# Kernel tail reworked: the last two token tiles combined on TensorE, with statistics, final norm and output store in halves; constant semaphores merged and warm-up matmul counts changed

A Trainium2 kernel in raw Bass, reviewed for correctness before it was run.

## The reference

~~~python
import math
import jax, jax.numpy as jnp
from jax import lax
import numpy as np
D_MODEL = 1024
BATCH = 1
SEQ = 512
DEPTH = 1
CHUNK = 64
SSD_HEADS = 8
SSD_HEAD_DIM = 64
SSD_WIDTH = SSD_HEADS * SSD_HEAD_DIM
SSD_GROUPS = 2
SSD_STATE = 128
CONV_WIDTH = 4
XBC_WIDTH = SSD_WIDTH + 2 * SSD_GROUPS * SSD_STATE
HGRN_HEADS = 4
HGRN_HEAD_DIM = 128
HGRN_WIDTH = HGRN_HEADS * HGRN_HEAD_DIM
HGRN_BLOCK = 32
MIX_WIDTH = SSD_WIDTH + HGRN_WIDTH
IN_WIDTH = SSD_WIDTH + XBC_WIDTH + SSD_HEADS + 4 * HGRN_WIDTH
N_EXPERT_GROUPS = 4
EXPERTS_PER_GROUP = 4
N_EXPERTS = N_EXPERT_GROUPS * EXPERTS_PER_GROUP
TOP_K = 2
EXPERT_DIM = 256
EPS = 1e-6
kernel_name = "hymba_ssd_hgrn2_hmoe_trunk"
def rmsnorm(x, w):
    xf = x.astype(jnp.float32)
    y = xf * lax.rsqrt(jnp.mean(xf * xf, axis=-1, keepdims=True) + EPS)
    return (y * w.astype(jnp.float32)).astype(x.dtype)
def causal_depthwise_conv(u, w, b):
    s = u.shape[1]
    up = jnp.pad(u, ((0, 0), (CONV_WIDTH - 1, 0), (0, 0)))
    out = b
    for k in range(CONV_WIDTH):
        out = out + w[k] * up[:, k:k + s]
    return out
def ssd_mixer(z, xbc, dt_raw, conv_w, conv_b, dt_bias, a_log, d_skip, norm_w):
    f32 = jnp.float32
    bsz, s, _ = z.shape
    nc = s // CHUNK
    hpg = SSD_HEADS // SSD_GROUPS
    xbc = jax.nn.silu(causal_depthwise_conv(xbc, conv_w, conv_b))
    xs, bm, cm = jnp.split(xbc, [SSD_WIDTH, SSD_WIDTH + SSD_GROUPS * SSD_STATE], axis=-1)
    xs = xs.astype(f32).reshape(bsz, nc, CHUNK, SSD_GROUPS, hpg, SSD_HEAD_DIM)
    bm = bm.astype(f32).reshape(bsz, nc, CHUNK, SSD_GROUPS, SSD_STATE)
    cm = cm.astype(f32).reshape(bsz, nc, CHUNK, SSD_GROUPS, SSD_STATE)
    dt = jax.nn.softplus(dt_raw.astype(f32) + dt_bias.astype(f32)).reshape(bsz, nc, CHUNK, SSD_GROUPS, hpg)
    a = -jnp.exp(a_log.astype(f32)).reshape(SSD_GROUPS, hpg)
    cum = jnp.cumsum(dt * a, axis=2)
    causal = jnp.tril(jnp.ones((CHUNK, CHUNK), dtype=bool))[None, None, :, :, None, None]
    seg = cum[:, :, :, None] - cum[:, :, None]
    decay = jnp.exp(jnp.where(causal, seg, -jnp.inf))
    cb = jnp.einsum('bctgn,bcsgn->bctsg', cm, bm)
    scores = cb[..., None] * decay * dt[:, :, None]
    y_intra = jnp.einsum('bctsgh,bcsghp->bctghp', scores, xs)
    decay_end = jnp.exp(cum[:, :, -1:] - cum) * dt
    states = jnp.einsum('bcsgn,bcsghp->bcghpn', bm, xs * decay_end[..., None])
    chunk_decay = jnp.exp(cum[:, :, -1])
    def step(h, inp):
        dec, st = inp
        return dec[..., None, None] * h + st, h
    h0 = jnp.zeros((bsz, SSD_GROUPS, hpg, SSD_HEAD_DIM, SSD_STATE), f32)
    _, h_prev = lax.scan(step, h0, (jnp.moveaxis(chunk_decay, 1, 0), jnp.moveaxis(states, 1, 0)))
    h_prev = jnp.moveaxis(h_prev, 0, 1)
    y_inter = jnp.einsum('bctgn,bcghpn->bctghp', cm, h_prev) * jnp.exp(cum)[..., None]
    y = y_intra + y_inter + d_skip.astype(f32).reshape(SSD_GROUPS, hpg)[..., None] * xs
    y = y.reshape(bsz, s, SSD_WIDTH) * jax.nn.silu(z.astype(f32))
    y = y.reshape(bsz, s, SSD_GROUPS, SSD_WIDTH // SSD_GROUPS)
    y = rmsnorm(y, norm_w.reshape(SSD_GROUPS, SSD_WIDTH // SSD_GROUPS))
    return y.reshape(bsz, s, SSD_WIDTH).astype(z.dtype)
def hgrn2_mixer(q, f_logit, i_in, g, lb, norm_w):
    f32 = jnp.float32
    bsz, s, _ = q.shape
    nb = s // HGRN_BLOCK
    shp = (bsz, nb, HGRN_BLOCK, HGRN_HEADS, HGRN_HEAD_DIM)
    forget = lb.astype(f32) + (1.0 - lb.astype(f32)) * jax.nn.sigmoid(f_logit.astype(f32))
    log_f = jnp.log(forget).reshape(shp)
    k = (1.0 - forget).reshape(shp)
    qf = q.astype(f32).reshape(shp)
    v = i_in.astype(f32).reshape(shp)
    b = jnp.cumsum(log_f, axis=2)
    b_ref = b[:, :, HGRN_BLOCK // 2:HGRN_BLOCK // 2 + 1]
    qs = qf * jnp.exp(b - b_ref)
    ks = k * jnp.exp(b_ref - b)
    causal = jnp.tril(jnp.ones((HGRN_BLOCK, HGRN_BLOCK), dtype=bool))
    scores = jnp.where(causal, jnp.einsum('bnthk,bnshk->bnhts', qs, ks), 0.0)
    o_intra = jnp.einsum('bnhts,bnshv->bnthv', scores, v)
    q_dec = qf * jnp.exp(b)
    k_end = k * jnp.exp(b[:, :, -1:] - b)
    blk_decay = jnp.exp(b[:, :, -1])
    def step(state, inp):
        qd, ke, vv, dec = inp
        o = jnp.einsum('bthk,bhkv->bthv', qd, state)
        state = dec[..., None] * state + jnp.einsum('bshk,bshv->bhkv', ke, vv)
        return state, o
    s0 = jnp.zeros((bsz, HGRN_HEADS, HGRN_HEAD_DIM, HGRN_HEAD_DIM), f32)
    _, o_inter = lax.scan(step, s0, (jnp.moveaxis(q_dec, 1, 0), jnp.moveaxis(k_end, 1, 0),
                                     jnp.moveaxis(v, 1, 0), jnp.moveaxis(blk_decay, 1, 0)))
    o = (o_intra + jnp.moveaxis(o_inter, 0, 1)).reshape(bsz, s, HGRN_HEADS, HGRN_HEAD_DIM)
    o = rmsnorm(o, norm_w.reshape(HGRN_HEADS, HGRN_HEAD_DIM)).reshape(bsz, s, HGRN_WIDTH)
    return (o * jax.nn.silu(g.astype(f32))).astype(q.dtype)
def hier_moe(h, router_group, router_expert, w_gate, w_up, w_down):
    f32 = jnp.float32
    bsz, s, d = h.shape
    t = h.reshape(-1, d)
    p_group = jax.nn.softmax((t @ router_group).astype(f32), axis=-1)
    g_idx = jnp.argmax(p_group, axis=-1)
    g_w = jnp.max(p_group, axis=-1)
    logits = (t @ router_expert).astype(f32).reshape(-1, N_EXPERT_GROUPS, EXPERTS_PER_GROUP)
    in_group = jnp.take_along_axis(logits, g_idx[:, None, None], axis=1)[:, 0]
    top_w, top_i = lax.top_k(jax.nn.softmax(in_group, axis=-1), TOP_K)
    top_w = top_w / jnp.sum(top_w, axis=-1, keepdims=True)
    expert_id = g_idx[:, None] * EXPERTS_PER_GROUP + top_i
    combine = jnp.sum(jax.nn.one_hot(expert_id, N_EXPERTS, dtype=f32)
                      * (g_w[:, None] * top_w)[..., None], axis=1)
    def expert_step(acc, inp):
        wg, wu, wd, c = inp
        hid = jax.nn.silu(t @ wg) * (t @ wu)
        return acc + c[:, None].astype(t.dtype) * (hid @ wd), None
    y, _ = lax.scan(expert_step, jnp.zeros_like(t), (w_gate, w_up, w_down, combine.T))
    return y.reshape(bsz, s, d)
def setup_inputs(seed: int = 0) -> dict:
    key = jax.random.key(seed)
    ks = jax.random.split(key, 24)
    f32 = jnp.float32
    nrm = lambda k, shp, sc: jax.random.normal(k, shp, f32) * sc
    dt0 = jnp.exp(jax.random.uniform(ks[5], (DEPTH, SSD_HEADS), f32, math.log(1e-3), math.log(1e-1)))
    return {
        "x": nrm(ks[0], (BATCH, SEQ, D_MODEL), 1.0),
        "norm_mix_w": 1.0 + nrm(ks[1], (DEPTH, D_MODEL), 0.02),
        "w_in": nrm(ks[2], (DEPTH, D_MODEL, IN_WIDTH), D_MODEL ** -0.5),
        "conv_w": nrm(ks[3], (DEPTH, CONV_WIDTH, XBC_WIDTH), CONV_WIDTH ** -0.5),
        "conv_b": nrm(ks[4], (DEPTH, XBC_WIDTH), 0.02),
        "dt_bias": dt0 + jnp.log(-jnp.expm1(-dt0)),
        "a_log": jnp.log(jax.random.uniform(ks[6], (DEPTH, SSD_HEADS), f32, 1.0, 16.0)),
        "d_skip": 1.0 + nrm(ks[7], (DEPTH, SSD_HEADS), 0.1),
        "ssd_norm_w": 1.0 + nrm(ks[8], (DEPTH, SSD_WIDTH), 0.02),
        "hgrn_lb_logits": nrm(ks[9], (DEPTH, HGRN_WIDTH), 0.1),
        "hgrn_norm_w": 1.0 + nrm(ks[10], (DEPTH, HGRN_WIDTH), 0.02),
        "w_out": nrm(ks[11], (DEPTH, MIX_WIDTH, D_MODEL), MIX_WIDTH ** -0.5),
        "norm_ffn_w": 1.0 + nrm(ks[12], (DEPTH, D_MODEL), 0.02),
        "router_group": nrm(ks[13], (DEPTH, D_MODEL, N_EXPERT_GROUPS), D_MODEL ** -0.5),
        "router_expert": nrm(ks[14], (DEPTH, D_MODEL, N_EXPERTS), D_MODEL ** -0.5),
        "w_gate": nrm(ks[15], (DEPTH, N_EXPERTS, D_MODEL, EXPERT_DIM), D_MODEL ** -0.5),
        "w_up": nrm(ks[16], (DEPTH, N_EXPERTS, D_MODEL, EXPERT_DIM), D_MODEL ** -0.5),
        "w_down": nrm(ks[17], (DEPTH, N_EXPERTS, EXPERT_DIM, D_MODEL), EXPERT_DIM ** -0.5),
        "final_norm_w": 1.0 + nrm(ks[18], (D_MODEL,), 0.02),
    }
def reference(x, norm_mix_w, w_in, conv_w, conv_b, dt_bias, a_log, d_skip, ssd_norm_w,
              hgrn_lb_logits, hgrn_norm_w, w_out, norm_ffn_w, router_group, router_expert,
              w_gate, w_up, w_down, final_norm_w):
    p = jax.nn.softmax(hgrn_lb_logits.astype(jnp.float32), axis=0)
    lower_bounds = jnp.cumsum(p, axis=0) - p[0:1]
    splits = [SSD_WIDTH, SSD_WIDTH + XBC_WIDTH, SSD_WIDTH + XBC_WIDTH + SSD_HEADS]
    splits = splits + [splits[-1] + HGRN_WIDTH * j for j in (1, 2, 3)]
    for l in range(DEPTH):
        h = rmsnorm(x, norm_mix_w[l])
        proj = h @ w_in[l]
        z, xbc, dt_raw, hq, hf, hi, hg = jnp.split(proj, splits, axis=-1)
        y_ssd = ssd_mixer(z, xbc, dt_raw, conv_w[l], conv_b[l], dt_bias[l], a_log[l],
                          d_skip[l], ssd_norm_w[l])
        y_hgrn = hgrn2_mixer(hq, hf, hi, hg, lower_bounds[l], hgrn_norm_w[l])
        x = x + jnp.concatenate([y_ssd, y_hgrn], axis=-1) @ w_out[l]
        h = rmsnorm(x, norm_ffn_w[l])
        x = x + hier_moe(h, router_group[l], router_expert[l], w_gate[l], w_up[l], w_down[l])
    return rmsnorm(x, final_norm_w)
_drawn_inputs = setup_inputs
def setup_inputs(seed=0):
    import zlib
    import numpy as np
    out = dict(_drawn_inputs(seed))
    spreads = {}
    factors = {'ssd_norm_w': 3.103, 'hgrn_norm_w': 3.097, 'norm_ffn_w': 2.897, 'final_norm_w': 2.906}
    for name, (base, spread) in spreads.items():
        noise = np.random.default_rng([zlib.crc32(name.encode()), seed]).standard_normal(out[name].shape)
        drawn = base * np.exp(spread * noise) if base else spread * noise
        out[name] = __import__('jax').numpy.asarray(drawn.astype(out[name].dtype))
    for name, factor in factors.items():
        out[name] = (out[name] * factor).astype(out[name].dtype)
    return out
~~~

## The kernel before

This version passed the check below.

Parts that the change does not touch are left out, as marked.

~~~python
from contextlib import ExitStack
import concourse.bass as bass
from concourse import mybir
ALU = mybir.AluOpType
ACT = mybir.ActivationFunctionType
AX_X = mybir.AxisListType.X
F32 = mybir.dt.float32
F32R = mybir.dt.float32r
BF16 = mybir.dt.bfloat16
F16 = mybir.dt.float16
I32 = mybir.dt.int32
U32 = mybir.dt.uint32
P = 128
UNIT = 2048
EPS = 1e-6
BLK = 32
NEG = -1e30
NO_SLOT = 2048
LN_TERMS = (13, 11, 9, 7, 5, 3)
class Chain:
    def __init__(self, eng, sem):
        self.eng, self.sem, self.n = eng, sem, 0
# ... lines 23 to 31 left out
def trunk(nc, x, x_first, w_units, w_dt, conv_w, conv_b, dt_bias, a_log, d_skip, ssd_norm_w, hgrn_lb_logits,
          hgrn_norm_w, norm_ffn_w, w_cols, w_router, w_gate_up, w_down, final_norm_w, out):
    _, T, D = x.shape
    TT = T // P
    KD = D // P
    CONV = conv_w.shape[1]
    SH = dt_bias.shape[1]
    SW = ssd_norm_w.shape[1]
    XBC = conv_w.shape[2]
    SP = SW // SH
    HW = hgrn_norm_w.shape[1]
    HH = HW // P
    GS = 2
    HPG = SH // GS
    GW = SW // GS
    MT = (SW + HW) // P
    NE = w_gate_up.shape[0]
    G = w_router.shape[1] // KD - NE
    EG = NE // G
    FE = w_gate_up.shape[3] // KD
    assert T == 512 and D == 1024 and XBC == SW + 2 * GS * P and HPG * P == 512 and FE == 256
    UC = UNIT // KD
# ... lines 54 to 83 left out
    U = unit_no
# ... lines 85 to 98 left out
    CONSTS = 6
    RAW = 3
    SPL = 2
    WSETS = 3
    A_SETS = 4
    HGB = 4
    HROW = D + 4
    NL = G + NE
    YB = 2
    STEPS = 4
    WARM = 10
    KS = KD // STEPS
    with ExitStack() as ctx:
        def sb(name, shape, dt=F32):
            return ctx.enter_context(nc.sbuf_tensor(name, shape, dt))
        def sem(name):
            return ctx.enter_context(nc.semaphore(name))
# ... lines 116 to 122 left out
        X = Xf[:, 0:TT * D].rearrange("p (t n) -> p t n", t=TT)
# ... lines 124 to 152 left out
        STEP = KS * (T + UC)
        FIRST = 4 * TT * HW
# ... lines 155 to 164 left out
        W = HH * P
# ... lines 166 to 180 left out
        S = part(W)
# ... lines 182 to 185 left out
        E = arena[:, conv0:conv0 + SH * P]
        xdt = arena[:, conv0 + 1024:conv0 + 1536]
        xw = arena[:, conv0 + 1536:conv0 + 2048]
        NC = TT * SH
# ... lines 190 to 229 left out
        r4 = part(6 * TT * 4).rearrange("p (i t n) -> p i t n", i=6, t=TT)
        r1 = part(20 * TT).rearrange("p (i t) -> p i t", i=20)
        tf = part(2 * TT).rearrange("p (c t) -> p c t", c=2)
        r16 = part(6 * TT * NE).rearrange("p (i t n) -> p i t n", i=6, t=TT)
        slot = part(2 * TT).rearrange("p (c t) -> p c t", c=2)
        mb = part(TT * NE // 2).bitcast(BF16).rearrange("p (t n) -> p t n", t=TT)
        before = part(P // 2).bitcast(BF16)
        onesb = part(P // 2).bitcast(BF16)
        gix = part(NE).bitcast(I32)
        six = part(NE).bitcast(I32)
        rnd = part(4)
        rounds = part(1).bitcast(I32)
        early = [raw[:, 1, 0:D], raw[:, 1, D:2 * D], arena[:, 0:D], arena[:, D:2 * D]]
        late = [arena[:, a:a + D] for a in range(8 * D, 12 * D, D)]
        assert ofs[0] <= 22528
        wch, wcl = acth[:, 0:UNIT], actl[:, 0:UNIT]
        def down_high(e):
            return wh[:, 0, :] if e == NE - 1 else wch
        def down_low(e):
            return wl[:, 0, :] if e == NE - 1 else wcl
        def hidden_high(e):
            return turn2[:, 0, :] if e == NE - 1 else hidh[:, :]
        def hidden_low(e):
            return turn2[:, 1, :] if e == NE - 1 else hidl[:, :]
        gth = [acth[:, UNIT + b * D:UNIT + (b + 1) * D] for b in range(2)]
        gtl = [actl[:, UNIT + b * D:UNIT + (b + 1) * D] for b in range(2)]
        bank = [ctx.enter_context(nc.psum_tensor(f"bank{i}", [P, 512], F32)) for i in range(8)]
        x_in = [sem(f"x_in{i}") for i in range(STEPS)]
        row_in = [sem(f"row_in{i}") for i in range(TT)]
        first_h = sem("first_h")
        first_l = sem("first_l")
        late_ok = sem("late_ok")
        diag_ok = sem("diag_ok")
        r_mm = sem("r_mm")
        f_sg = sem("f_sg")
        cv_u = sem("cv_u")
        const_in = sem("const_in")
        dtw_in = sem("dtw_in")
        raw_in = [sem(f"raw_in{i}") for i in range(RAW)]
        xres_in = sem("xres_in")
        out_st = sem("out_st")
        pool_step = sem("pool_step")
        dve_step = sem("dve_step")
        act_step = sem("act_step")
        const_ok = sem("const_ok")
        ones_ok = sem("ones_ok")
        std_ok = sem("std_ok")
        tr_ok = sem("tr_ok")
        ah_ok = sem("ah_ok")
        al_ok = sem("al_ok")
        cols_t = sem("cols_t")
        hc_ok = sem("hc_ok")
        wh_ok = sem("wh_ok")
        wl_ok = sem("wl_ok")
        wlp_ok = sem("wlp_ok")
        grp = sem("grp")
        ev_act = sem("ev_act")
        ev_dve = sem("ev_dve")
# ... lines 288 to 315 left out
        gt_th = sem("gt_th")
        ss_mm = sem("ss_mm")
        ss_exp = sem("ss_exp")
        ss_m = sem("ss_m")
        ss_y = sem("ss_y")
        ss_h = sem("ss_h")
        ss_ev = sem("ss_ev")
        hs_ok = sem("hs_ok")
        yz_ok = sem("yz_ok")
        yg_ok = sem("yg_ok")
        mixw_in = sem("mixw_in")
        gw_ok = sem("gw_ok")
        eps_ok = sem("eps_ok")
        lb_exp = sem("lb_exp")
        lg_c = sem("lg_c")
        ffw_in = sem("ffw_in")
        h2_st = sem("h2_st")
        rt_in = sem("rt_in")
        moe_mem = sem("moe_mem")
        h2_ok = sem("h2_ok")
        lg_mm = sem("lg_mm")
        sq_ok = sem("sq_ok")
        rs_ok = sem("rs_ok")
        rtw_ok = sem("rtw_ok")
        rth_ok = sem("rth_ok")
# ... lines 341 to 370 left out
        hid_ok = sem("hid_ok")
        hid_tr = sem("hid_tr")
        hh_ok = sem("hh_ok")
        hl_ok = sem("hl_ok")
        dn = sem("dn")
        y0_ok = sem("y0_ok")
        y1_ok = sem("y1_ok")
        next_ok = sem("next_ok")
        pool_tick = sem("pool_tick")
        res_ok = sem("res_ok")
        fsd_ok = sem("fsd_ok")
        fin_ok = sem("fin_ok")
        ra_in = [sem(f"ra_in{b}") for b in range(A_SETS)]
        rb_in, rc_in = ([sem(f"{n}{b}") for b in range(WSETS)] for n in ("rb_in", "rc_in"))
        gat_in = [sem(f"gat_in{j}") for j in range(HGB)]
        sca_out = [sem(f"sca_out{j}") for j in range(YB)]
        early_in = sem("early_in")
        segw_ok = sem("segw_ok")
        early_ok = sem("early_ok")
        six_v = sem("six_v")
        six_mm = sem("six_mm")
        six_ok = sem("six_ok")
        h2_dram = nc.dram_tensor("h2_dram", (T, HROW), F32, kind="Internal").ap()
        pairs_dram = nc.dram_tensor("pairs_dram", (2 * T, D), F32, kind="Internal").ap()
        AHEAD_DVE = ((gl_ok, 2), (hl_ok, 1), (hid_ok, 1))
        CAP = 112
        MOST = (T + CAP - 1) // CAP
        PERM = [(e % G) * EG + e // G for e in range(NE)]
        PER_Y = NE // YB
        def later_rounds(eng, body):
            eng.wait_ge(routed, 1)
            n = eng.value_load(rounds[0:1, 0:1], min_val=1, max_val=MOST)
# ... lines 403 to 425 left out
        def _(sp):
# ... lines 427 to 431 left out
            for tt in range(TT):
                sp.dma_start(xrow[:, tt, :], x[0, tt * P:(tt + 1) * P, :]).then_inc(row_in[tt], 16)
            n = 0
            for dst, src in (
# ... lines 436 to 445 left out
            for u in range(2, n_front):
                if u == n_in:
                    sp.wait_ge(cv_u, XBC // P)
                    sp.dma_start(bc[:, 0:SW], ssd_norm_w[0:1, :].broadcast_to([P, SW])).then_inc(mixw_in, 16)
                    sp.dma_start(bc[:, SW:SW + HW], hgrn_norm_w[0:1, :].broadcast_to([P, HW])).then_inc(mixw_in, 16)
                if u > RAW:
                    split_by(sp, u - RAW)
# ... lines 453 to 455 left out
            sp.wait_ge(yg_ok, TT)
            sp.dma_start(bc[:, :], norm_ffn_w[0:1, :].broadcast_to([P, D])).then_inc(ffw_in, 16)
            sp.dma_start(wcol, w_cols).then_inc(rt_in, 16)
            sp.dma_start(rt[:, :, :].rearrange("p k n -> p (k n)"), w_router).then_inc(rt_in, 16)
# ... lines 460 to 463 left out
            def load_c(e):
                sp.dma_start(raw_c[e % WSETS], w_down[PERM[e]]).then_inc(rc_in[e % WSETS], 16)
            def sp_round(r, base, first_round=False):
                for e in range(WSETS if first_round else 0, NE + 1):
                    if e < NE and not (first_round and e < A_SETS):
# ... lines 469 to 476 left out
                    if e < NE:
                        if e == 0:
                            sp.wait_ge(early_ok, r * TT)
                        else:
                            sp.wait_ge(wlb_ok, (base + max(e - WSETS + 1, 0)) * 2)
                        load_b(e)
            def load_early(rows_done, first_round=False):
                for j in range(YB):
                    sp.wait_ge(sca_out[j], rows_done)
# ... lines 486 to 488 left out
                for tt in range(TT):
                    sp.dma_start(early[tt], pairs_dram[tt * P:(tt + 1) * P, :]).then_inc(early_in, 16)
            def sp_later(r, base):
                sp_round(r, base)
# ... lines 493 to 504 left out
            load_c(2)
            sp.wait_ge(gat_in[0], 16)
            load_a(3)
            sp_round(0, 0, True)
            sp.wait_ge(h2_ok, 2 * (n_front - n_in))
            sp.dma_start(bc[:, :], final_norm_w[None, :].broadcast_to([P, D])).then_inc(ffw_in, 16)
            load_early((NE - G) // YB * 16, True)
            n = later_rounds(sp, sp_later)
            for j in range(YB):
                sp.wait_ge(sca_out[j], n * (16 * PER_Y))
            for tt in range(TT):
                sp.dma_start(late[tt], pairs_dram[T + tt * P:T + (tt + 1) * P, :]).then_inc(row_in[tt], 16)
            for tt in range(TT):
                sp.wait_ge(fin_ok, tt + 1)
                sp.dma_start(out[0, tt * P:(tt + 1) * P, :], late[tt]).then_inc(out_st, 16)
            sp.wait_ge(out_st, 16 * TT)
        @block.gpsimd
        def _(pool):
            ch = Chain(pool, pool_step)
            gp = nc.gpsimd
            gp.memset(eps[:, 0:1], EPS)
            gp.memset(eps[:, 1:2], 4 * EPS).then_inc(eps_ok, 1)
            gp.memset(ones[:, :], 1.0).then_inc(ones_ok, 1)
            gp.memset(ident[:, :], 0.0)
            gp.memset(fold[:, :], 0.0)
            ch.link(gp.memset(upto[:, :], 1.0))
            gp.affine_select(out=ident[:, :], in_=ident[:, :], compare_op=ALU.not_equal, fill=1.0, base=0,
                             pattern=[[-1, P]], channel_multiplier=1)
            gp.affine_select(out=upto[:, :], in_=upto[:, :], compare_op=ALU.is_ge, fill=0.0, base=0,
                             pattern=[[1, P]], channel_multiplier=-1)
            ch.link(gp.affine_select(out=fold[:, :], in_=fold[:, :], compare_op=ALU.not_equal, fill=1.0, base=0,
                                     pattern=[[-1, SH]], channel_multiplier=1))
            gp.affine_select(out=fold[:, :], in_=fold[:, :], compare_op=ALU.not_equal, fill=1.0, base=-SH,
                             pattern=[[-1, SH]], channel_multiplier=1).then_inc(const_ok, 1)
            for s in range(STEPS):
                c = slice(s * UNIT // STEPS, (s + 1) * UNIT // STEPS)
# ... lines 541 to 548 left out
            def weigh_gate(n, j):
                pool.wait_ge(ev_dve, evacuated(unit_end[U["g"][n]] - 2 + j)[1])
                c, t2 = slice(n * UC, (n + 1) * UC), slice(2 * j, 2 * j + 2)
                gp.tensor_tensor(sg[:, t2, c], sg[:, t2, c],
                                 bc[:, SW + n * UC:SW + (n + 1) * UC].unsqueeze(1).broadcast_to([P, 2, UC]),
                                 ALU.mult).then_inc(gw_ok, 1)
            split_unit(1)
# ... lines 556 to 599 left out
            def gather(base, e, first_round):
# ... lines 601 to 608 left out
                gp.indirect_dma_start(hg[j][0:CAP, :], None, h2_dram,
                                      bass.IndirectOffsetOnAxis(ap=gix[0:CAP, PERM[e]:PERM[e] + 1], axis=0),
                                      bounds_check=T - 1, oob_is_err=False).then_inc(gat_in[j], 16)
            def split_a(step, e):
                b = e % A_SETS
# ... lines 614 to 620 left out
            def scatter(r, base, e):
# ... lines 622 to 627 left out
                gp.indirect_dma_start(pairs_dram, bass.IndirectOffsetOnAxis(ap=six[0:CAP, PERM[e]:PERM[e] + 1], axis=0),
                                      ysb[j][0:CAP, :], None, bounds_check=2 * T - 1, oob_is_err=False)\
                    .then_inc(sca_out[j], 16)
            def pool_round(r, base, first_round=False):
                if not first_round:
                    pool.wait_ge(tab_ok, r + 1)
# ... lines 634 to 650 left out
            pool_round(0, 0, True)
            later_rounds(pool, pool_round)
        def conv_at(jj):
            return cvx[:, jj % 2, :] if jj < 4 else bct[:, jj - 4, :]
# ... lines 655 to 657 left out
        def _(act):
# ... lines 659 to 661 left out
            def round_unit(u):
                act.wait_ge(raw_in[u % RAW], 16 * (u // RAW + (u % RAW > 0)))
                if u >= SPL:
                    act.wait_ge(grp, unit_end[u - SPL])
                sc.activation(wh[:, u % SPL, :], raw[:, u % RAW, :], ACT.Copy).then_inc(wh_ok, 1)
            def root(dst, sums, scale, e=0):
                return sc.activation(dst, sums, ACT.Sqrt, scale=scale, bias=eps[:, e:e + 1])
            def round_turned(done, tt, banks=None):
                for i in (2 * tt, 2 * tt + 1):
                    act.wait_ge(tr_ok, done - 2 * TT + i + 1)
                    half = i % 2
                    src = bank[i if banks is None else banks[half]]
                    dst = acth[:, :].rearrange("p (k t) -> p k t", k=KD)[:, 4 * half:4 * half + 4, tt * P:(tt + 1) * P]
                    sc.activation(dst, src[:, :].rearrange("p (k t) -> p k t", k=4), ACT.Copy).then_inc(ah_ok, 1)
            act.wait_ge(eps_ok, 1)
            root(hidh[:, 0:1], eps[:, 0:1], 1.0)
            turned = acth[:, :].rearrange("p (k t) -> p k t", k=KD)
            def round_input(k):
                sc.activation(turned[:, k, :], xt[k], ACT.Copy, scale=wmix[:, k:k + 1]).then_inc(ah_ok, 1)
            for s in range(STEPS):
                c = slice(s * UNIT // STEPS, (s + 1) * UNIT // STEPS)
                act.wait_ge(x_in[s], 16)
                round_input(2 * s)
                sc.activation(wh[:, 0, c], w_first[s], ACT.Copy).then_inc(first_h, 1)
                round_input(2 * s + 1)
            act.wait_ge(dtw_in, 16)
            sc.activation(dtwb[:, :, 0, :], dtw3, ACT.Copy).then_inc(dtw_h, 1)
            round_unit(1)
            for tt in range(TT):
                act.wait_ge(row_in[tt], 16)
                last = sc.activation(xrow[:, tt, :], xrow[:, tt, :], ACT.Square, accum_out=st[:, 0, tt:tt + 1])
            ch.link(last)
            root(st[:, 2, 0:TT], st[:, 0, 0:TT], 1.0 / D).then_inc(std_ok, 1)
            round_unit(2)
            g = gates = 0
            used_gate = []
            for what, n in order:
# ... lines 699 to 746 left out
                elif what == "dt_tokens":
                    act.wait_ge(dt_abs, 1)
                    sc.activation(sm[:, 9, 0:SH], bc8[:, 1, :], ACT.Exp)
                    sc.activation(sm[:, 2, :], sm[:, 1, :], ACT.Exp, scale=-1.0).then_inc(dt_exp, 1)
                elif what == "cum":
                    act.wait_ge(cum_ok, 1)
# ... lines 753 to 772 left out
                elif what == "hg_scores":
# ... lines 774 to 780 left out
                    sc.activation(dst[64:96, :, 96:128], src[64:96, :, 96:128], ACT.Copy)
                    sc.activation(ket, bank[2][:, :], ACT.Copy).then_inc(hg_sb, 1)
                elif what == "hg_out":
                    i = n
                    act.wait_ge(hg_o, i + 1)
                    if i >= 1:
                        act.wait_ge(hg_ev, i)
                    sc.activation(sq, bank[5][:, :], ACT.Square).then_inc(hg_sq, 1)
                elif what == "conv_t":
                    j = n
                    act.wait_ge(cv_t, j + 1)
                    src = bank[7 if j % 2 else 2][:, :].rearrange("p (t n) -> p t n", t=TT)
                    dst = xs[:, :, j * P:(j + 1) * P] if j < 4 else btok[:, :, (j - 4) * P:(j - 3) * P]
                    sc.activation(dst, src, ACT.Copy).then_inc(cv_ev, 1)
                elif what == "ssd_scores":
                    act.wait_ge(ss_mm, n + 1)
# ... lines 797 to 810 left out
                elif what == "roots":
                    act.wait_ge(hg_ev, TT)
                    root(st[:, 5, 0:16], st[:, 3, 0:16], 4.0 / P, 1)
                    root(st[:, 5, 16:16 + 3 * GS], st[:, 3, 16:16 + 3 * GS], 1.0 / GW, 1).then_inc(std_ok, 1)
                elif what == "turn":
                    round_turned(2 * TT, n, turn_banks[n])
                    if n == 1:
                        root(hidh[:, 0:1], eps[:, 0:1], 1.0)
            root(st[:, 5, 16 + 3 * GS:24], st[:, 3, 16 + 3 * GS:24], 1.0 / GW, 1).then_inc(std_ok, 1)
            round_turned(2 * TT, 2, turn_banks[2])
            round_turned(2 * TT, 3, turn_banks[3])
# ... lines 822 to 830 left out
            def turned_high(s):
                for n in (2 * s, 2 * s + 1):
                    act.wait_ge(tk_ok, n + 1)
                    if n >= 2:
                        act.wait_ge(rk_ok, n - 1)
                    sc.activation(turnh[n % 2], bank[2 + n % 4][:, 0:UC], ACT.Copy).then_inc(tkh_ok, 1)
            def store_rows(u):
                act.wait_ge(h2_ok, unit_end[u] - n_in_groups)
# ... lines 839 to 842 left out
            def round_a(r, e, which=(0, 1)):
                act.wait_ge(ra_in[e % A_SETS], set_uses(r, e, A_SETS) * 16)
                for c in halves(which):
                    sc.activation(wh[:, 0, c], raw_a[e % A_SETS][:, c], ACT.Copy).then_inc(wha_ok, 1)
            def round_b(r, e):
                act.wait_ge(rb_in[e % WSETS], set_uses(r, e, WSETS) * 16)
                for c in halves((0, 1)):
                    sc.activation(wh[:, 1, c], raw_b[e % WSETS][:, c], ACT.Copy).then_inc(whb_ok, 1)
            def round_c(r, base, e):
                if e == NE - 1:
# ... lines 853 to 856 left out
                for c in halves((0, 1)):
                    sc.activation(down_high(e)[:, c], raw_c[e % WSETS][:, c], ACT.Copy).then_inc(whc_ok, 1)
            act.wait_ge(rtw_ok, 1)
            sc.activation(rth[:, :, 0:NL], rtw, ACT.Copy).then_inc(rth_ok, 1)
            last_half = len(halves_out) - 1
            for s, (u, tp) in enumerate(halves_out):
# ... lines 863 to 875 left out
            act.wait_ge(rs_ok, 1)
            root(st[:, 5, 0:TT], st[:, 0, 0:TT], 1.0 / D).then_inc(std_ok, 1)
            store_rows(n_front - 1)
            act.wait_ge(rs_ok, 2)
# ... lines 880 to 885 left out
            act.wait_ge(e2_in, 1)
            sc.activation(r1[:, 4], r1[:, 5], ACT.Exp).then_inc(e2_ok, 1)
            ch.link(sc.activation(dec[:, 0, 0:1], ident[:, 0:1], ACT.Silu))
            def round_tokens(step, b):
                for h in range(2):
                    act.wait_ge(g_tr, step * 2 + (h + 1))
                    sc.activation(gth[b][:, h * 512:(h + 1) * 512], bank[2 + h][:, :], ACT.Copy).then_inc(gh_ok, 1)
            def silu(step, e):
                act.wait_ge(gu_b, step + 1)
                sc.activation(sil, bank[e % 2][:, 0:FE], ACT.Silu,
                              scale=hg[e % HGB][:, D:D + 1]).then_inc(sil_ok, 1)
            def round_hidden(step, e):
                act.wait_ge(hid_tr, step + 1)
                sc.activation(hidden_high(e), bank[4][:, 0:FE], ACT.Copy).then_inc(hh_ok, 1)
            def act_expert(r, base, e, first_round):
                step, b = base + e, e % 2
# ... lines 902 to 920 left out
                y_free(act, r, e, first_round)
                sc.activation(ysb[e % YB][:, 0:512], bank[5][:, :], ACT.Copy).then_inc(y0_ok, 1)
                act.wait_ge(dn, step * 2 + 4)
                sc.activation(ysb[e % YB][:, 512:1024], bank[6][:, :], ACT.Copy).then_inc(y1_ok, 1)
            def act_round(r, base, first_round=False):
                if not first_round:
                    act.wait_ge(dn, base * 2 + 2)
# ... lines 928 to 930 left out
                round_tokens(base, 0)
                act.wait_ge(gu_a, base + 1)
                round_a(r, 1, (0,))
                round_tokens(base + 1, 1)
                round_a(r, 1, (1,))
                silu(base, 0)
                round_b(r, 1)
                for e in range(NE):
                    act_expert(r, base, e, first_round)
            act.sem_inc(y0_ok, 1)
            act.sem_inc(y1_ok, 1)
            act_round(0, 0, True)
            later_rounds(act, act_round)
            ch.link(sc.activation(dec[:, 0, 0:1], ident[:, 0:1], ACT.Sqrt))
            for tt in range(TT):
                act.wait_ge(res_ok, tt + 1)
                ch.link(sc.activation(X[:, tt, :], late[tt], ACT.Square, accum_out=st[:, 0, tt:tt + 1]))
                root(st[:, 5, tt:tt + 1], st[:, 0, tt:tt + 1], 1.0 / D).then_inc(fsd_ok, 1)
        @block.vector
        def _(dve):
            ve = nc.vector
            ch = Chain(dve, dve_step)
            def rest_turned(done, tt, banks=None):
                for i in (2 * tt, 2 * tt + 1):
                    dve.wait_ge(ah_ok, done + i + 1)
                    half = i % 2
                    src = bank[i if banks is None else banks[half]]
                    ks = slice(4 * half, 4 * half + 4)
                    dst = actl[:, :].rearrange("p (k t) -> p k t", k=KD)[:, ks, tt * P:(tt + 1) * P]
                    hi = acth[:, :].rearrange("p (k t) -> p k t", k=KD)[:, ks, tt * P:(tt + 1) * P].bitcast(F32)
                    ve.tensor_tensor(dst, src[:, :].rearrange("p (k t) -> p k t", k=4), hi,
# ... lines 962 to 966 left out
            def hg_normed(tt):
                for hd in range(HH):
                    c = slice(SW + hd * P, SW + (hd + 1) * P)
                    ve.scalar_tensor_tensor(X[:, tt, c], X[:, tt, c], st[:, 1, tt * HH + hd:tt * HH + hd + 1],
                                            sg[:, tt, hd * P:(hd + 1) * P], ALU.mult, ALU.mult)
            def ssd_normed(tt):
                for gr in range(GS):
                    c = slice(gr * GW, (gr + 1) * GW)
                    ins = ve.scalar_tensor_tensor(X[:, tt, c], X[:, tt, c],
                                                  st[:, 1, 16 + tt * GS + gr:17 + tt * GS + gr],
                                                  bc[:, c], ALU.mult, ALU.mult)
                ins.then_inc(yg_ok, 1)
            for k in range(KD):
                dve.wait_ge(ah_ok, k + 1)
                t = slice(k * T, (k + 1) * T)
                ve.scalar_tensor_tensor(actl[:, t], xt[k], wmix[:, k:k + 1], acth[:, t].bitcast(F32), ALU.mult,
                                        ALU.subtract).then_inc(al_ok, 1)
            def spread():
                dve.wait_ge(std_ok, 1)
                ch.link(ve.reciprocal(rx[:, 0, :], st[:, 2, 0:TT]))
                ve.tensor_scalar(rx[:, 1, :], rx[:, 0, :], 0.5, None, ALU.mult)
                dve.wait_ge(const_ok, 1)
                ve.tensor_tensor(rdiag.rearrange("p (t n) -> p t n", t=TT),
                                 ident[:, :].unsqueeze(1).broadcast_to([P, TT, P]),
                                 rx[:, 0, :].unsqueeze(2).broadcast_to([P, TT, P]), ALU.mult).then_inc(diag_ok, 1)
                dve.wait_ge(r_mm, 1)
                ch.link(ve.tensor_copy(rbc, bank[6][:, :]))
            def place_cum(t):
                ve.tensor_tensor(segw[t].rearrange("p (h t) -> p h t", h=SH),
                                 pieces.unsqueeze(1).broadcast_to([3 * NC, SH, P]),
                                 own[:, t * SH:(t + 1) * SH].unsqueeze(2).broadcast_to([3 * NC, SH, P]),
                                 ALU.mult).then_inc(segw_ok, 1)
            g = gates = 0
            owed = None
            for what, n in order:
# ... lines 1002 to 1109 left out
                elif what == "hg_decays":
# ... lines 1111 to 1119 left out
                    NB = W // BLK
# ... lines 1121 to 1256 left out
            def weigh_rows(s):
# ... lines 1258 to 1260 left out
                ve.tensor_tensor(X[:, t2, c], xres[:, t2, c],
                                 bc[:, c].unsqueeze(1).broadcast_to([P, 2, UC]), ALU.mult).then_inc(h2_ok, 1)
            dve.wait_ge(xres_in, 16)
            add_residual(0)
# ... lines 1265 to 1290 left out
            dve.wait_ge(sq_ok, 1)
            ve.tensor_reduce(st[:, 0, 0:TT], ss, AX_X, ALU.add).then_inc(rs_ok, 1)
            weigh_rows(len(halves_out) - 1)
            dve.wait_ge(std_ok, 4)
            ve.reciprocal(rs[:, :, 0], st[:, 5, 0:TT]).then_inc(rs_ok, 1)
            dve.wait_ge(lg_mm, 1)
            dve.wait_ge(rs_ok, 2)
# ... lines 1298 to 1356 left out
            ch.link(ve.tensor_reduce(r1[:, 1:3], r4[:, 2:4], AX_X, ALU.add))
            ve.tensor_tensor(r1[:, 5], r1[:, 2], r1[:, 1], ALU.subtract).then_inc(e2_in, 1)
            ve.scalar_tensor_tensor(tf[:, 0], r1[:, 3], float(T), tokc[:, :, 0], ALU.mult, ALU.add)
            ch.link(ve.scalar_tensor_tensor(tf[:, 1], r1[:, 3], float(-T), tokc[:, :, 1], ALU.mult, ALU.add))
# ... lines 1361 to 1388 left out
            def dve_expert(r, base, e, first_round):
# ... lines 1390 to 1403 left out
                if e + 2 < NE:
                    split_b(step + 2, e + 2, 0)
                    split_b(step + 2, e + 2, 1)
            def dve_round(r, base, first_round=False):
                if not first_round:
                    for j in range(YB):
# ... lines 1410 to 1436 left out
                for tt in range(TT):
                    ve.scalar_tensor_tensor(early[tt], early[tt], r1[:, 10, tt:tt + 1], xres[:, tt, :], ALU.mult,
                                            ALU.add).then_inc(early_ok, 1)
            def gates():
                dve.wait_ge(ge_ok, 1)
                ch.link(ve.tensor_reduce(r1[:, 6], r4[:, 1], AX_X, ALU.add))
                dve.wait_ge(e2_ok, 1)
                ch.link(ve.tensor_scalar(r1[:, 7], r1[:, 4], 1.0, None, ALU.add))
                ch.link(ve.tensor_tensor(r1[:, 7], r1[:, 7], r1[:, 6], ALU.mult))
                ch.link(ve.reciprocal(r1[:, 8], r1[:, 7]))
                ch.link(ve.tensor_tensor(r1[:, 9], r1[:, 8], r1[:, 4], ALU.mult))
                ch.link(ve.tensor_scalar(r1[:, 12], r1[:, 3], -1.0, 1.0, ALU.mult, ALU.add))
                ve.tensor_tensor(r1[:, 13:15], r1[:, 8:10], r1[:, 12:13].broadcast_to([P, 2, TT]), ALU.mult)
                ch.link(ve.tensor_tensor(r1[:, 15:17], r1[:, 8:10], r1[:, 3:4].broadcast_to([P, 2, TT]), ALU.mult))
                ve.tensor_tensor(r1[:, 10], r1[:, 13], r1[:, 16], ALU.add)
                ch.link(ve.tensor_tensor(r1[:, 11], r1[:, 14], r1[:, 15], ALU.add))
            for freed, n in AHEAD_DVE:
                dve.sem_inc(freed, n)
            dve_round(0, 0, True)
            n = later_rounds(dve, dve_round)
            dve.wait_ge(early_ok, n * TT)
            dve.wait_ge(ffw_in, 32)
            def add_late(tt):
                dve.wait_ge(row_in[tt], 32)
                ve.scalar_tensor_tensor(late[tt], late[tt], r1[:, 11, tt:tt + 1], early[tt], ALU.mult,
                                        ALU.add).then_inc(res_ok, 1)
            def final_norm(tt):
                dve.wait_ge(fsd_ok, tt + 1)
                ch.link(ve.reciprocal(st[:, 1, tt:tt + 1], st[:, 5, tt:tt + 1]))
                ve.scalar_tensor_tensor(late[tt], late[tt], st[:, 1, tt:tt + 1], bc[:, :], ALU.mult,
                                        ALU.mult).then_inc(fin_ok, 1)
            add_late(0)
            for tt in range(1, TT):
                add_late(tt)
                final_norm(tt - 1)
            final_norm(TT - 1)
        @block.tensor
        def _(pe):
            te = nc.tensor
            ak = acth[:, :].rearrange("p (k t) -> p k t", k=KD)
            al = actl[:, :].rearrange("p (k t) -> p k t", k=KD)
            def keep_warm(n):
                for _ in range(n):
                    te.matmul(bank[1][:, 0:P], ones[:, :], upto[:, :], start=True, stop=True)
            pe.wait_ge(ones_ok, 1)
            for _ in range(WARM):
                te.matmul(bank[1][:, 0:P], ones[:, :], ones[:, :], start=True, stop=True)
            def products(acc_ap, terms):
                n = len(terms)
                for j, (a, b) in enumerate(terms):
                    ins = te.matmul(acc_ap, a, b, start=(j == 0), stop=(j == n - 1))
                return ins
            def turn_mixed(tt):
                pe.wait_ge(yg_ok, tt + 1)
                for half in range(2):
                    for k in range(4):
                        ins = te.transpose(bank[turn_banks[tt][half]][:, k * P:(k + 1) * P],
                                           X[:, tt, (4 * half + k) * P:(4 * half + k + 1) * P], ident[:, :])
                    ins.then_inc(tr_ok, 1)
            def unit(u, g, parts=(0, 1)):
# ... lines 1497 to 1523 left out
            def constant_columns():
                pe.wait_ge(const_in, 16 * CONSTS)
                te.transpose(bank[3][:, 0:44], rows[0:44, :], ident[0:44, 0:44]).then_inc(cols_t, 1)
            def spread_roots():
                pe.wait_ge(diag_ok, 1)
                te.matmul(bank[6][:, :], ones[:, :], rdiag, start=True, stop=True).then_inc(r_mm, 1)
            def dt_products():
                pe.wait_ge(dtw_l, 1)
# ... lines 1532 to 1803 left out
            def gate_up_a(r, step, e, b):
# ... lines 1805 to 1810 left out
                else:
                    wait_a(pe, r, e + 1)
                gate_up(b, 0, (2, 3), False, False).then_inc(gu_a, 1)
            def first_gate_up_a(r, step):
                uh = wh[:, 0, :].rearrange("p (k n) -> p k n", k=KD // 2)
# ... lines 1816 to 1829 left out
            def gate_up_b(step, b):
                pe.wait_ge(gl_ok, step * 2 + 4)
                pe.wait_ge(wlb_ok, step * 2 + 2)
                gate_up(b, 1, range(4), False, True).then_inc(gu_b, 1)
            def turn_hidden(step):
                pe.wait_ge(hid_ok, step + 2)
                pe.wait_ge(hl_ok, step + 1)
                for k in range(2):
                    ins = te.transpose(bank[4][:, k * P:(k + 1) * P], hid[:, k * P:(k + 1) * P], ident[:, :])
                ins.then_inc(hid_tr, 1)
            def pe_expert(r, base, e):
# ... lines 1841 to 1853 left out
                for h in range(2):
                    pe.wait_ge(y0_ok if h == 0 else y1_ok, step + 1)
                    terms = []
                    for k in range(2):
                        c, n = slice(k * P, (k + 1) * P), slice(h * 512, (h + 1) * 512)
                        hh, hl = hidden_high(e)[:, c], hidden_low(e)[:, c]
                        terms += [(hh, c3h[:, k, n]), (hh, c3l[:, k, n]), (hl, c3h[:, k, n])]
                    products(bank[5 + h][:, :], terms).then_inc(dn, 1)
                    if e == NE - 2 and h == 0:
                        turn_hidden(step + 1)
            def pe_round(r, base):
                find_all(r)
                keep_warm(8)
                find_targets(r)
                keep_warm(4)
                turn_tokens(r, base, 0)
                keep_warm(4)
                first_gate_up_a(r, base)
                turn_tokens(r, base, 1)
                gate_up_b(base, 0)
                for e in range(NE):
                    pe_expert(r, base, e)
            pe_round(0, 0)
            later_rounds(pe, pe_round)
_SENT = ["x", "x_first", "w_units", "w_dt", "conv_w", "conv_b", "dt_bias", "a_log", "d_skip", "ssd_norm_w",
         "hgrn_lb_logits", "hgrn_norm_w", "norm_ffn_w", "w_cols", "w_router", "w_gate_up", "w_down",
         "final_norm_w"]
def kernel(**inputs):
    import numpy as np
    import concourse.bacc as bacc
    from concourse.bass_utils import run_bass_kernel_spmd
    sent = {name: np.asarray(a) for name, a in inputs.items()}
    w_in, w_out = sent["w_in"][0], sent["w_out"][0]
    dt0 = sent["ssd_norm_w"].shape[1] + sent["conv_w"].shape[2]
    dt1 = dt0 + sent["dt_bias"].shape[1]
    kd = w_in.shape[0] // P
# ... lines 1890 to 1907 left out
    for name in _SENT:
        a = np.ascontiguousarray(sent[name])
        arrays[f"in_{name}_dram"] = a
        args.append(nc.dram_tensor(f"in_{name}_dram", a.shape, mybir.dt.from_np(a.dtype), kind="ExternalInput").ap())
    shape = np.shape(inputs["x"])
    args.append(nc.dram_tensor("out_0_dram", shape, F32, kind="ExternalOutput").ap())
# ... lines 1914 to 1917 left out
~~~

## The change

The change shortens the end of the kernel. For token tiles 2 and 3 the sum of the early part and the gated late part moves from VectorE to TensorE: an identity matmul places `early` in PSUM ahead of time, and a matmul with a diagonal of late gates adds `late` once its rows arrive. ScalarE squares each half straight from PSUM, VectorE normalises from PSUM, and the last tile is stored in two halves so that the store starts sooner. Extra dummy matmuls keep the PE clock up, and `ones_ok` and `eps_ok` are folded into `const_ok` to free two semaphores for `sum_mm` and `diag_in`.

~~~diff
--- before.py
+++ after.py
@@ -239,8 +239,9 @@
         six = part(NE).bitcast(I32)
         rnd = part(4)
         rounds = part(1).bitcast(I32)
         early = [raw[:, 1, 0:D], raw[:, 1, D:2 * D], arena[:, 0:D], arena[:, D:2 * D]]
+        late_diag = [gate[:, 0, i * P:(i + 1) * P] for i in range(2)]
         late = [arena[:, a:a + D] for a in range(8 * D, 12 * D, D)]
         assert ofs[0] <= 22528
         wch, wcl = acth[:, 0:UNIT], actl[:, 0:UNIT]
         def down_high(e):
@@ -271,9 +272,8 @@
         pool_step = sem("pool_step")
         dve_step = sem("dve_step")
         act_step = sem("act_step")
         const_ok = sem("const_ok")
-        ones_ok = sem("ones_ok")
         std_ok = sem("std_ok")
         tr_ok = sem("tr_ok")
         ah_ok = sem("ah_ok")
         al_ok = sem("al_ok")
@@ -324,9 +324,8 @@
         yz_ok = sem("yz_ok")
         yg_ok = sem("yg_ok")
         mixw_in = sem("mixw_in")
         gw_ok = sem("gw_ok")
-        eps_ok = sem("eps_ok")
         lb_exp = sem("lb_exp")
         lg_c = sem("lg_c")
         ffw_in = sem("ffw_in")
         h2_st = sem("h2_st")
@@ -379,8 +378,10 @@
         pool_tick = sem("pool_tick")
         res_ok = sem("res_ok")
         fsd_ok = sem("fsd_ok")
         fin_ok = sem("fin_ok")
+        sum_mm = sem("sum_mm")
+        diag_in = sem("diag_in")
         ra_in = [sem(f"ra_in{b}") for b in range(A_SETS)]
         rb_in, rc_in = ([sem(f"{n}{b}") for b in range(WSETS)] for n in ("rb_in", "rc_in"))
         gat_in = [sem(f"gat_in{j}") for j in range(HGB)]
         sca_out = [sem(f"sca_out{j}") for j in range(YB)]
@@ -513,19 +514,23 @@
             for j in range(YB):
                 sp.wait_ge(sca_out[j], n * (16 * PER_Y))
             for tt in range(TT):
                 sp.dma_start(late[tt], pairs_dram[T + tt * P:T + (tt + 1) * P, :]).then_inc(row_in[tt], 16)
-            for tt in range(TT):
+            for tt in range(TT - 1):
                 sp.wait_ge(fin_ok, tt + 1)
                 sp.dma_start(out[0, tt * P:(tt + 1) * P, :], late[tt]).then_inc(out_st, 16)
-            sp.wait_ge(out_st, 16 * TT)
+            for h in range(2):
+                c = slice(h * 512, (h + 1) * 512)
+                sp.wait_ge(fin_ok, TT + h)
+                sp.dma_start(out[0, (TT - 1) * P:TT * P, c], late[TT - 1][:, c]).then_inc(out_st, 16)
+            sp.wait_ge(out_st, 16 * (TT + 1))
         @block.gpsimd
         def _(pool):
             ch = Chain(pool, pool_step)
             gp = nc.gpsimd
             gp.memset(eps[:, 0:1], EPS)
-            gp.memset(eps[:, 1:2], 4 * EPS).then_inc(eps_ok, 1)
-            gp.memset(ones[:, :], 1.0).then_inc(ones_ok, 1)
+            gp.memset(eps[:, 1:2], 4 * EPS).then_inc(const_ok, 1)
+            gp.memset(ones[:, :], 1.0).then_inc(const_ok, 1)
             gp.memset(ident[:, :], 0.0)
             gp.memset(fold[:, :], 0.0)
             ch.link(gp.memset(upto[:, :], 1.0))
             gp.affine_select(out=ident[:, :], in_=ident[:, :], compare_op=ALU.not_equal, fill=1.0, base=0,
@@ -672,9 +677,9 @@
                     half = i % 2
                     src = bank[i if banks is None else banks[half]]
                     dst = acth[:, :].rearrange("p (k t) -> p k t", k=KD)[:, 4 * half:4 * half + 4, tt * P:(tt + 1) * P]
                     sc.activation(dst, src[:, :].rearrange("p (k t) -> p k t", k=4), ACT.Copy).then_inc(ah_ok, 1)
-            act.wait_ge(eps_ok, 1)
+            act.wait_ge(const_ok, 1)
             root(hidh[:, 0:1], eps[:, 0:1], 1.0)
             turned = acth[:, :].rearrange("p (k t) -> p k t", k=KD)
             def round_input(k):
                 sc.activation(turned[:, k, :], xt[k], ACT.Copy, scale=wmix[:, k:k + 1]).then_inc(ah_ok, 1)
@@ -939,14 +944,27 @@
                     act_expert(r, base, e, first_round)
             act.sem_inc(y0_ok, 1)
             act.sem_inc(y1_ok, 1)
             act_round(0, 0, True)
-            later_rounds(act, act_round)
+            n = later_rounds(act, act_round)
+            act.wait_ge(early_ok, n * TT)
+            for i in range(2):
+                sc.activation(late_diag[i], ident[:, :], ACT.Copy, scale=r1[:, 11, 2 + i:3 + i]).then_inc(diag_in, 1)
             ch.link(sc.activation(dec[:, 0, 0:1], ident[:, 0:1], ACT.Sqrt))
-            for tt in range(TT):
+            for tt in range(2):
                 act.wait_ge(res_ok, tt + 1)
                 ch.link(sc.activation(X[:, tt, :], late[tt], ACT.Square, accum_out=st[:, 0, tt:tt + 1]))
                 root(st[:, 5, tt:tt + 1], st[:, 0, tt:tt + 1], 1.0 / D).then_inc(fsd_ok, 1)
+            for tt in range(2, TT):
+                act.wait_ge(sum_mm, 2 * tt - 3)
+                ch.link(sc.activation(X[:, tt, 0:512], bank[2 * tt - 4][:, :], ACT.Square,
+                                      accum_out=st[:, 0, tt:tt + 1]))
+                sc.activation(st[:, 2, tt:tt + 1], st[:, 0, tt:tt + 1], ACT.Identity, scale=1.0 / D, bias=eps[:, 0:1])
+                act.wait_ge(sum_mm, 2 * tt - 2)
+                ch.link(sc.activation(X[:, tt, 512:1024], bank[2 * tt - 3][:, :], ACT.Square,
+                                      accum_out=st[:, 3, tt:tt + 1]))
+                sc.activation(st[:, 5, tt:tt + 1], st[:, 3, tt:tt + 1], ACT.Sqrt, scale=1.0 / D,
+                              bias=st[:, 2, tt:tt + 1]).then_inc(fsd_ok, 1)
         @block.vector
         def _(dve):
             ve = nc.vector
             ch = Chain(dve, dve_step)
@@ -984,9 +1002,9 @@
             def spread():
                 dve.wait_ge(std_ok, 1)
                 ch.link(ve.reciprocal(rx[:, 0, :], st[:, 2, 0:TT]))
                 ve.tensor_scalar(rx[:, 1, :], rx[:, 0, :], 0.5, None, ALU.mult)
-                dve.wait_ge(const_ok, 1)
+                dve.wait_ge(const_ok, 3)
                 ve.tensor_tensor(rdiag.rearrange("p (t n) -> p t n", t=TT),
                                  ident[:, :].unsqueeze(1).broadcast_to([P, TT, P]),
                                  rx[:, 0, :].unsqueeze(2).broadcast_to([P, TT, P]), ALU.mult).then_inc(diag_ok, 1)
                 dve.wait_ge(r_mm, 1)
@@ -1464,22 +1482,32 @@
                 dve.wait_ge(fsd_ok, tt + 1)
                 ch.link(ve.reciprocal(st[:, 1, tt:tt + 1], st[:, 5, tt:tt + 1]))
                 ve.scalar_tensor_tensor(late[tt], late[tt], st[:, 1, tt:tt + 1], bc[:, :], ALU.mult,
                                         ALU.mult).then_inc(fin_ok, 1)
+            def final_norm_halves(tt):
+                dve.wait_ge(fsd_ok, tt + 1)
+                ch.link(ve.reciprocal(st[:, 1, tt:tt + 1], st[:, 5, tt:tt + 1]))
+                for h in range(2):
+                    c = slice(h * 512, (h + 1) * 512)
+                    ins = ve.scalar_tensor_tensor(late[tt][:, c], bank[2 * tt - 4 + h][:, :], st[:, 1, tt:tt + 1],
+                                                  bc[:, c], ALU.mult, ALU.mult)
+                    if h == 1 or tt == TT - 1:
+                        ins.then_inc(fin_ok, 1)
             add_late(0)
-            for tt in range(1, TT):
-                add_late(tt)
-                final_norm(tt - 1)
-            final_norm(TT - 1)
+            add_late(1)
+            final_norm(0)
+            final_norm(1)
+            final_norm_halves(2)
+            final_norm_halves(3)
         @block.tensor
         def _(pe):
             te = nc.tensor
             ak = acth[:, :].rearrange("p (k t) -> p k t", k=KD)
             al = actl[:, :].rearrange("p (k t) -> p k t", k=KD)
             def keep_warm(n):
                 for _ in range(n):
                     te.matmul(bank[1][:, 0:P], ones[:, :], upto[:, :], start=True, stop=True)
-            pe.wait_ge(ones_ok, 1)
+            pe.wait_ge(const_ok, 2)
             for _ in range(WARM):
                 te.matmul(bank[1][:, 0:P], ones[:, :], ones[:, :], start=True, stop=True)
             def products(acc_ap, terms):
                 n = len(terms)
@@ -1862,20 +1890,34 @@
                     if e == NE - 2 and h == 0:
                         turn_hidden(step + 1)
             def pe_round(r, base):
                 find_all(r)
-                keep_warm(8)
+                keep_warm(9)
                 find_targets(r)
-                keep_warm(4)
+                keep_warm(12)
                 turn_tokens(r, base, 0)
                 keep_warm(4)
                 first_gate_up_a(r, base)
                 turn_tokens(r, base, 1)
                 gate_up_b(base, 0)
                 for e in range(NE):
                     pe_expert(r, base, e)
             pe_round(0, 0)
-            later_rounds(pe, pe_round)
+            n = later_rounds(pe, pe_round)
+            keep_warm(8)
+            pe.wait_ge(early_ok, n * TT)
+            for tt in range(2, TT):
+                for h in range(2):
+                    te.matmul(bank[2 * tt - 4 + h][:, :], ident[:, :], early[tt][:, h * 512:(h + 1) * 512], start=True,
+                              stop=False)
+            for _ in range(20):
+                te.matmul(bank[7][:, 0:P], ones[:, :], upto[:, :], start=True, stop=True)
+            pe.wait_ge(diag_in, 2)
+            for tt in range(2, TT):
+                pe.wait_ge(row_in[tt], 32)
+                for h in range(2):
+                    te.matmul(bank[2 * tt - 4 + h][:, :], late_diag[tt - 2], late[tt][:, h * 512:(h + 1) * 512],
+                              start=False, stop=True).then_inc(sum_mm, 1)
 _SENT = ["x", "x_first", "w_units", "w_dt", "conv_w", "conv_b", "dt_bias", "a_log", "d_skip", "ssd_norm_w",
          "hgrn_lb_logits", "hgrn_norm_w", "norm_ffn_w", "w_cols", "w_router", "w_gate_up", "w_down",
          "final_norm_w"]
 def kernel(**inputs):
~~~

## The check

The check is the build for the chip, then a run in the instruction-level simulator with its race detector on. The run must end, and the outputs must be finite and agree with the reference within bounds. The ways it can end:

A. it passes
B. a data race: two accesses to the same memory (SBUF, PSUM or DRAM) that nothing orders, a PSUM bank conflict among them
C. a semaphore race: a wait that different increments can meet, or an increment or clear that is not ordered with a wait and can change what the wait sees
D. deadlock or hang: instructions wait on each other for ever, whether the build finds the cycle, the simulator stops, or the run times out
E. NaN or inf turns up in an output or on the way
F. wrong values: finite, but they differ from the reference by more than the check allows
G. a read of memory that was never written or still holds another tile's data, or an access out of bounds
H. the build refuses the kernel: no space, an operand or instruction that the hardware rules do not allow, or a check of the builder such as low-precision accumulation
I. the chip stops the program with an error

## The review, before the run

**Merged constants.** Pool now increments `const_ok` three times, in program order: after the second `eps` memset, after `ones`, and after the last `fold` select. ACT waits for 1 and reads `eps`. PE waits for 2 and reads `ones`. DVE's wait in `spread` moves from 1 to 3 for `ident`. All increments come from one engine, so each value has one meaning. A leftover `const_ok, 1` wait in an unshown part would now pass too early. The shown users of `ident` carry none, and the one visible wait was raised.

**Banks 0 to 3 at the tail.** `2 * tt - 4 + h` gives banks 0, 1 for tile 2 and banks 2, 3 for tile 3.
- Banks 0 and 1 held gate/up results. PE has passed `hid_ok` for the last expert, which follows both the SiLU read and the DVE read.
- Banks 2 and 3 held turned tokens. `gl_ok` and the `gh_ok` path cover their readers.
- `keep_warm(8)` writes bank 1 before the identity matmul, on the same engine. The 20 later warm matmuls go to bank 7, so no open group is cleared.
- ACT may still be copying from bank 5 or 6, which the tail does not touch.

**Accumulation.** Each bank gets one `start=True, stop=False` over 512 columns, then one `start=False, stop=True`. No other matmul enters that bank between them. As the Trainium skill's PSUM page says, the start flag clears the written bits of its own bank only, so four groups open in four banks are independent.

**`sum_mm`.** PE produces 1, 2 for tile 2 and 3, 4 for tile 3. ACT waits for `2 * tt - 3` and `2 * tt - 2`, which is 1, 2, 3, 4. Each Square follows the matmul that finishes its bank. DVE reads the bank only after `fsd_ok`, so ACT and DVE never share a bank at once.

**`late` overwritten in place.** PE reads `late[tt]` after `row_in[tt]` reaches 32. DVE writes it after `fsd_ok >= tt + 1`, which follows both matmuls through `sum_mm`. This is ordered.

**`early` and `r1[:, 11]`.** PE and ACT both wait for `early_ok` at `n * TT`. DVE already used this wait, and `later_rounds` already returns `n` to SP and DVE. The gates are linked in DVE before the tail. The index `2 + i` matches `late_diag[tt - 2]`, and a diagonal equals its transpose.

**Statistics.** The first half's sum becomes `sum/D + eps` in `st[:, 2, tt]`, which is then the bias of the Sqrt over the second half's sum. The accumulator reads are separated by `ch.link`. The Identity write precedes the linked Square on the same in-order engine, so the Sqrt sees it. The result is `sqrt((s0 + s1)/D + eps)`.

**Output counts.** `fin_ok` goes 1, 2, 3 for tiles 0 to 2 (tile 2 increments only at `h == 1`), then 4 and 5. SP waits for 1, 2, 3, then `TT + h` = 4, 5. Five stores make 80, which is `16 * (TT + 1)`. The two halves of the last tile are disjoint bytes.

**Deadlock.** ACT builds the diagonals before waiting for `res_ok`. DVE does both `add_late` calls before `final_norm(0)`. PE waits only for `diag_in`, `early_ok` and `row_in`. There is no cycle.

**Numerics and rules.** An fp32 matmul of N=512 is already used in `spread_roots`. Off-diagonal zeros multiply finite rows, because every pair row has been scattered before the late load. The DVE operation takes one PSUM input. The semaphore total is unchanged.

**Least trusted place:** `late_diag = [gate[:, 0, ...]]`. The declaration and aliases of `gate` are not shown, and ACT writes it before the last scatters are known to be done. Aliasing with `sil` or `hid` would be ordered, since the last expert's chain returns to ACT through `hid_tr` and `dn`. Aliasing with a scatter source would race. It must also be F32 with at least 256 columns, and its use as a front-phase gate buffer suggests that it is.

A 0.82, B 0.07, C 0.02, D 0.02, E 0.01, F 0.02, G 0.01, H 0.03, I 0.00

Forecast: A

## The result

The version passed the check. It also gave the right result on a Trainium2 chip.

## Which parts matter

Each of these was run through the same check:

- the change without its part at lines 943 to 949 (from `later_rounds(act, act_round)`) of the kernel before: deadlocked ("DeadlockException: Deadlock detected! / simulate(): machine quiescent with 17 timeline(s) still parked — deadlock: /   core 0 I-2690: parked on DeviceAcquire { device: Engine { engine: Activation, component: WAIT_STAGE }, role: OTHER, parts: DeviceParts { mask: 65535, mode: 0 } }")

## Why

**The handover of tiles 2 and 3.** The change takes two of the four `add_late` calls away from DVE, so `res_ok` now reaches 2. ACT matches this with `for tt in range(2):`, whose waits are 1 and 2. For tiles 2 and 3 it waits on `sum_mm` at `2 * tt - 3` and `2 * tt - 2`, which gives 1, 2, 3, 4. PE raises `sum_mm` once after each of its four accumulating matmuls. ACT raises `diag_in` twice and PE waits for 2.

The run with a part left out shows how tightly these counts fit. In it ACT keeps its old tail while every other engine has the new one.
- ACT's old loop waits for `res_ok` 3 on its third trip. DVE's code holds only `add_late(0)` and `add_late(1)`, so no third increment exists.
- ACT's third `fsd_ok` increment stands after that wait in ACT's code. DVE, after `final_norm(1)`, waits for `fsd_ok` 3 in `final_norm_halves(2)`.
- SP waits for `fin_ok` 3, which is raised inside `final_norm_halves(2)`.
- PE waits for `diag_in` 2, which nothing raises.

The simulator reported a deadlock with an instruction parked on the Activation engine's wait stage among the parked timelines. It does not name the semaphore, so the exact wait is read from the code.

**The open accumulation groups.** The four identity matmuls use `start=True, stop=False` on banks 0 to 3, one group in each bank. The 20 warm-up matmuls between opening and closing go to `bank[7]`. Sent through `keep_warm`, which writes bank 1 with `start=True`, they would have cleared the written bits of that bank. The second half of tile 2 would then have lost its `early` part or had it replaced (not run). `keep_warm(8)` is harmless to these groups because it precedes the identity matmuls on the same engine.

**Reuse of the banks.** The last expert uses bank 1, because `e % 2` is 1 for `e = 15`. `AHEAD_DVE` starts `hid_ok` at 1, and `turn_hidden` waits for `step + 2`, so PE passes it only after the last hidden tile exists. Banks 2 and 3 are covered by `pe.wait_ge(gl_ok, step * 2 + 4)`, with a head start of 2. At the tail ACT and DVE read a given bank in turn, because DVE waits for `fsd_ok`, which ACT raises after both of its squares.

**`late` and its stores.** PE reads `late[tt]` after `row_in[tt]` reaches 32. DVE overwrites it after `fsd_ok`, which follows both matmuls. Tile 2 raises `fin_ok` only at `h == 1`, so SP's store of the whole tile at 3 cannot start after half of it. The last tile raises 4 and 5, matched by `TT + h`. Five stores make 80, which is `16 * (TT + 1)`. An increment at both halves of tile 2 would have let SP read bytes that DVE was still writing (not run).

**Constants.** Pool raises `const_ok` in order for `eps`, `ones` and the selects, and the waits are 1, 2 and 3. Leaving DVE's wait at 1 would have let `ident` be read too early (not run).

**Statistics.** The first half's sum becomes `s0/D + eps` and is then the bias of the Sqrt over `s1/D`, so eps enters once.

**Not settled.** No run isolates the constants, the bank choice or the halved stores. Nothing shown says whether the checked input needed more than one routing round, or whether the new warm-up counts save time. The safety of `late_diag` inside `gate` rests on the passing race detector.

## On a chip

A simulator pass does not show that the added warm-up matmuls keep the PE clock up; the Trainium skill's page "TensorE: Matmul & The Clock Gate" says the clock depends on recent activity over a free-running window. The result is also right on a Trainium2 chip, but no timing is shown.

## The review in hindsight

The forecast was right. The deciding steps were the counts: `sum_mm` 1 to 4 against ACT's four waits, `fin_ok` 1 to 5 against SP's, and "Five stores make 80". Sending the warm matmuls to bank 7 and keeping one group per bank closed the PSUM question.

One real gap is the deadlock paragraph. It says "There is no cycle" from the order of the instructions, but it never counts `res_ok` (two increments, two waits) or `diag_in` (two increments, one wait for 2). The run with ACT's tail left out hung with no cycle needed: in the code, ACT's third `res_ok` wait and PE's `diag_in` wait simply have no increment to meet them. The remark that PE has passed `hid_ok` is true, but it leaves out the head start of 1 and the wait of `step + 2` that make it so.

The least trusted place, `late_diag` inside `gate`, gave no fault in the check or on the chip.

## What to carry to other kernels

When work moves from one engine to another, recount every semaphore on the old path as well as the new one: a wait whose increment has gone hangs without any cycle, as the run with ACT's old tail did. When matmuls are placed between the opening and the closing of an accumulation group, check that none of them starts a group in the same PSUM bank, since on trn2 the start flag clears the written bits of the whole bank in the quadrants it writes (the Trainium skill, "PSUM — Partial Sum Buffer").
